# A change to a kernel

A Trainium2 kernel in Tile for eight cores. Each change is traced through the code before it is run; then its result is given, and at the end why.

## The inputs

From the reference program:

~~~python
D_MODEL = 2048
BATCH = 1
SEQ = 256
DEPTH = 2
N_A_LAYERS = DEPTH // 2
N_B_LAYERS = DEPTH - N_A_LAYERS
N_META = 16
D_FF = 4 * D_MODEL
GDN_HEAD_DIM = 128
GDN_QK_HEADS = D_MODEL // 128
GDN_V_HEADS = 2 * GDN_QK_HEADS
GDN_QK_DIM = GDN_QK_HEADS * GDN_HEAD_DIM
GDN_V_DIM = GDN_V_HEADS * GDN_HEAD_DIM
GDN_CONV_DIM = 2 * GDN_QK_DIM + GDN_V_DIM
GDN_IN_DIM = GDN_CONV_DIM + GDN_V_DIM + 2 * GDN_V_HEADS
GDN_CONV_K = 4
CHUNK = 64
DIFF_HEADS = D_MODEL // 256
DIFF_QK_DIM = 128
DIFF_V_DIM = 2 * DIFF_QK_DIM
DIFF_Q_DIM = DIFF_HEADS * 2 * DIFF_QK_DIM
DIFF_KV_DIM = DIFF_Q_DIM + DIFF_HEADS * DIFF_V_DIM
ROT_DIM = DIFF_QK_DIM // 4
ROPE_THETA = 500000.0
Q_BLOCK = 128
EPS = 1e-6
kernel_name = 'yoco_gdn_diffattn_hybrid'
_drawn_inputs = setup_float32
def setup_float32(seed: int = 0) -> dict:
    key = jax.random.key(0)
    ks = jax.random.split(key, 17)
    f32 = jnp.float32
    def dense(k, shape, fan_in):
        return jax.random.normal(k, shape, f32) * fan_in ** -0.5
    def gain(k, shape):
        return 1.0 + 0.05 * jax.random.normal(k, shape, f32)
    x = jax.random.normal(ks[0], (BATCH, SEQ, D_MODEL), f32)
    meta_tokens = jax.random.normal(ks[1], (N_META, D_MODEL), f32)
    norm_gains = gain(ks[2], (DEPTH, 4, D_MODEL))
    mlp_w_up = dense(ks[3], (DEPTH, D_MODEL, D_FF), D_MODEL)
    mlp_w_down = dense(ks[4], (DEPTH, D_FF, D_MODEL), D_FF)
    gdn_w_in = dense(ks[5], (N_A_LAYERS, D_MODEL, GDN_IN_DIM), D_MODEL)
    gdn_conv_w = dense(ks[6], (N_A_LAYERS, GDN_CONV_K, GDN_CONV_DIM), GDN_CONV_K)
    gdn_a_log = jnp.log(jax.random.uniform(ks[7], (N_A_LAYERS, GDN_V_HEADS), f32, 1.0, 16.0))
    dt = jnp.exp(jax.random.uniform(ks[8], (N_A_LAYERS, GDN_V_HEADS), f32,
                                    math.log(1e-3), math.log(1e-1)))
    gdn_dt_bias = dt + jnp.log(-jnp.expm1(-dt))
    gdn_o_norm = gain(ks[9], (N_A_LAYERS, GDN_HEAD_DIM))
    gdn_w_out = dense(ks[10], (N_A_LAYERS, GDN_V_DIM, D_MODEL), GDN_V_DIM)
    kv_norm = gain(ks[11], (D_MODEL,))
    w_kv = dense(ks[12], (D_MODEL, DIFF_KV_DIM), D_MODEL)
    diff_w_q = dense(ks[13], (N_B_LAYERS, D_MODEL, DIFF_Q_DIM), D_MODEL)
    diff_lambda = 0.1 * jax.random.normal(ks[14], (N_B_LAYERS, 4, DIFF_QK_DIM), f32)
    diff_subln = gain(ks[15], (N_B_LAYERS, DIFF_V_DIM))
    diff_w_o = dense(ks[16], (N_B_LAYERS, DIFF_HEADS * DIFF_V_DIM, D_MODEL), DIFF_HEADS * DIFF_V_DIM)
    return {'x': x, 'meta_tokens': meta_tokens, 'norm_gains': norm_gains,
            'mlp_w_up': mlp_w_up, 'mlp_w_down': mlp_w_down,
            'gdn_w_in': gdn_w_in, 'gdn_conv_w': gdn_conv_w, 'gdn_a_log': gdn_a_log,
            'gdn_dt_bias': gdn_dt_bias, 'gdn_o_norm': gdn_o_norm, 'gdn_w_out': gdn_w_out,
            'kv_norm': kv_norm, 'w_kv': w_kv, 'diff_w_q': diff_w_q, 'diff_lambda': diff_lambda,
            'diff_subln': diff_subln, 'diff_w_o': diff_w_o}
def setup_float32(seed=0):
    import zlib
    import numpy as np
    out = dict(_drawn_inputs(seed))
    spreads = {}
    factors = {'diff_lambda': 14.21}
    for name, (base, spread) in spreads.items():
        noise = np.random.default_rng([zlib.crc32(name.encode()), seed]).standard_normal(out[name].shape)
        drawn = base * np.exp(spread * noise) if base else spread * noise
        out[name] = __import__('jax').numpy.asarray(drawn.astype(out[name].dtype))
    for name, factor in factors.items():
        out[name] = (out[name] * factor).astype(out[name].dtype)
    return out
def setup_inputs():
    return {k: jnp.asarray(v).astype(jnp.bfloat16) for k, v in setup_float32(0).items()}
~~~

## The kernel

This version passes the check below. Parts that the changes do not touch are left out, as marked.

~~~python
import math
import ml_dtypes
import numpy as np
import concourse.bass as bass
from concourse import mybir
BF = mybir.dt.bfloat16
F32 = mybir.dt.float32
ALU = mybir.AluOpType
ACTF = mybir.ActivationFunctionType
AX = mybir.AxisListType
ALL8 = ("core_a", "core_b", "hbm")
GROUPS = [list(range(8))]
D = 2048
KT = 16
EPS = 1e-6
NEG = -1e30
LAMBDA_INIT = 0.8 - 0.6 * math.exp(-0.3)
NMETA = 16
LTOT = 272
RING = 37
def input_shard_spec():
    return {
        "mlp_w_up": (None, None, ALL8),
        "mlp_w_down": (None, ALL8, None),
        "gdn_w_out": (None, ALL8, None),
        "gdn_a_log": (None, ALL8),
        "gdn_dt_bias": (None, ALL8),
        "diff_w_q": (None, None, ALL8),
        "diff_w_o": (None, ALL8, None),
    }
def _slot_positions(s):
    if s == 0:
        return np.array([p for r in range(8) for p in [2 * r, 2 * r + 1] + [16 + 16 * r + j for j in range(16)]])
    return np.arange(144, 272)
# ... lines 35 to 52 left out
    pm = np.zeros((128, 32))
# ... lines 54 to 63 left out
    names.append([k for k in t if k not in names[0] + names[1]])
# ... lines 65 to 80 left out
def kernel(tc, ins, outs):
    nc = tc.nc
    out = outs[0]
    V, A, G, T, SY = nc.vector, nc.scalar, nc.gpsimd, nc.tensor, nc.sync
# ... lines 85 to 90 left out
    with es:
        P = es.enter_context(tc.sbuf_pool(name="per", bufs=1))
        W = es.enter_context(tc.sbuf_pool(name="wring", bufs=RING))
        S2 = es.enter_context(tc.sbuf_pool(name="scr", bufs=2))
        PM = es.enter_context(tc.psum_pool(name="pmm", bufs=3))
        PG = es.enter_context(tc.psum_pool(name="pg", bufs=5))
        PN = PG
        def st(shape, dt, name):
            return P.tile(shape, dt, name=name)
        SHARE = {
# ... lines 101 to 109 left out
        def sc(shape, dt, tag):
            if tag not in SHARE:
                return S2.tile(shape, dt, name=tag, tag=tag)
            w = 576 if dt == BF else 288
            t = S2.tile([128, w], dt, name=tag, tag=SHARE[tag])
            n = int(np.prod(shape[1:]))
            v = t[0 : shape[0], 0:n]
            return v if len(shape) == 2 else v.rearrange("p (a b) -> p a b", a=shape[1])
        def bank(pool, shape, dt=F32):
            tag = pool.name if hasattr(pool, "name") and isinstance(pool.name, str) else "b"
            t = pool.tile([128, 512] if dt == F32 else [128, 1024], dt, name="bank_%s" % ("f" if dt == F32 else "h"), tag="bank")
            return t
        def pview(pool, p, dims, dt=F32):
            t = bank(pool, None, dt)
            n = int(np.prod(dims))
            v = t[0:p, 0:n]
            if len(dims) == 2:
                return v.rearrange("p (a b) -> p a b", a=dims[0])
            if len(dims) == 3:
                return v.rearrange("p (a b c) -> p a b c", a=dims[0], b=dims[1])
            return v
        def bc(ap, axis, n):
            shape = list(ap.shape)
            shape.insert(axis, n)
            return ap.unsqueeze(axis).to_broadcast(shape)
        rr = [0]
        def evac(o, i):
            rr[0] += 1
            if rr[0] % 2:
                A.copy(o, i)
            else:
                V.tensor_copy(o, i)
        A.preload_act_table_set("natural_log_exp_and_others")
# ... lines 143 to 145 left out
        def rsqrt(o, i, e=0, scale=1.0):
            p = o.shape[0]
            shape = list(o.shape)
            n = int(np.prod(shape[1:]))
            t = S2.tile([128, 512], F32, name="lnt", tag="lnt")[0:p, 0:n]
            if len(shape) == 3:
                t = t.rearrange("p (a b) -> p a b", a=shape[1])
            A.activation(t, i, ACTF.Ln, bias=epsc[0:p, e : e + 1], scale=scale)
            A.activation(o, t, ACTF.Exp, scale=-0.5)
        xin = ins["x"]
        meta = ins["meta_tokens"]
        CH = [(0, 16), (16, 128), (144, 128)]
        def wraw():
            return W.tile([128, 1024], BF, name="wu", tag="wu")
        ct = [st([128, b.shape[1]], BF, "ct%d" % i) for i, b in enumerate(big)]
        x_t = []
        for src in (xin[0, 0:128, :], meta[:, :], xin[0, 128:256, :]):
            n = src.shape[0]
            hs_ = [wraw(), wraw()]
            for i in range(2):
                SY.dma_start(out=hs_[i][0:n, :], in_=src[:, i * 1024 : i * 1024 + 1024])
            if not x_t:
                SY.dma_start(out=ct[0][:], in_=big_d[0][:, :])
            x_t.append(hs_)
        x_t = [x_t[1], x_t[0], x_t[2]]
        def C(name, p=128, n=None):
            i, o, w = off[name]
            return ct[i][0:p, o : o + (w if n is None else n)]
        rows1 = st([128, 128], BF, "rows1")
        G.dma_start(out=rows1[:], in_=ins["norm_gains"].rearrange("l g (k f) -> (l g k) f", f=128))
        rows2 = st([64, 128], BF, "rows2")
        cw = ins["gdn_conv_w"]
        gpid = nc.gpsimd.partition_id()
        r0 = 0
        for base, per in ((0, 256), (2048, 256), (4096, 512)):
            nt = per // 128
            for tap in range(4):
                G.dma_start(
                    out=rows2[r0 + tap * nt : r0 + (tap + 1) * nt, :],
                    in_=cw[0, tap, bass.ds(gpid * per + base, per)].rearrange("(a f) -> a f", f=128),
                )
            r0 += 4 * nt
        G.dma_start(out=rows2[32:33, :], in_=ins["gdn_o_norm"][:, :])
        G.dma_start(out=rows2[33:35, :], in_=ins["diff_subln"].rearrange("o (k f) -> (o k) f", f=128))
        G.dma_start(out=rows2[35:51, :], in_=ins["kv_norm"].rearrange("(k f) -> k f", f=128))
        albc = st([128, 4], BF, "albc")
        dtbc = st([128, 4], BF, "dtbc")
        G.dma_start(out=albc[:], in_=ins["gdn_a_log"][0, :].partition_broadcast(128))
        G.dma_start(out=dtbc[:], in_=ins["gdn_dt_bias"][0, :].partition_broadcast(128))
        rope = st([32, 544], F32, "rope")
        lamt = st([128, 512], BF, "lamt")
        win = ins["gdn_w_in"]
        wba = st([128, KT, 8], BF, "wba")
        def wunit(src):
            t = W.tile([128, 1024], BF, name="wu", tag="wu")
            a = src.shape[1]
            SY.dma_start(out=t[:].rearrange("p (a b) -> p a b", a=a), in_=src)
            return t
        def wcols256(w2d, c0):
            units = []
            for u in range(4):
                src = w2d[u * 512 : (u + 1) * 512, c0].rearrange("(k p) c -> p k c", p=128)
                units.append(wunit(src))
            return lambda k, j: units[k // 4][:, (k % 4) * 256 + j * 128 : (k % 4) * 256 + j * 128 + 128]
        def transpose_rows(rows, n, name):
            ps = pview(PN, 128, [n], BF)
            T.transpose(ps, rows[0:n, :], C("ident", n, n))
            o = st([128, n], F32, name)
            V.tensor_copy(o[:], ps)
            return o
        qk_w = [wcols256(win[0], bass.ds(pid * 256 + 0, 256))]
        SY.dma_start(out=ct[1][:], in_=big_d[1][:, :])
        for j, base in ((0, 12288), (4, 12320)):
            SY.dma_start(
                out=wba[:, :, j : j + 4],
                in_=win[0, :, bass.ds(pid * 4 + base, 4)].rearrange("(k p) c -> p k c", p=128),
            )
        qk_w.append(wcols256(win[0], bass.ds(pid * 256 + 2048, 256)))
        gt = transpose_rows(rows1, 128, "gt")
        g2 = transpose_rows(rows2, 51, "g2")
        def gain(l, g):
            o = (l * 4 + g) * 16
            return gt[:, o : o + 16]
        kvn = g2[:, 35:51]
        subg = st([128, 2], F32, "subg")
        V.tensor_scalar(subg[:], g2[:, 33:35], 1.0 - LAMBDA_INIT, None, ALU.mult)
        onh = g2[:, 32:33]
        cvh = g2[:, 0:32]
        def conv_tap(tile, tap):
            if tile < 2:
                c = 0 + tap * 2 + tile
            elif tile < 4:
                c = 8 + tap * 2 + (tile - 2)
            else:
                c = 16 + tap * 4 + (tile - 4)
            return cvh[:, c : c + 1]
        dg = []
        for i, tg_ in enumerate(("mact0", "mact1", "recv0_0", "recv0_1")):
            dt_ = S2.tile([128, 2, 4, 128], BF, name="dg", tag=tg_, bufs=1)
            for j in range(2):
                for tap in range(4):
                    G.tensor_scalar(dt_[:, j, tap, :], C("ident"), conv_tap(2 * i + j, tap), None, ALU.mult)
            dg.append(dt_)
        def silu(o, i, n):
            e = sc([128, 2, 144], F32, "sg0")[:, :, 0:n]
            A.activation(e, i, ACTF.Exp, scale=-1.0)
            V.tensor_scalar(e, e, 1e15, None, ALU.min)
            A.activation(e, e, ACTF.Ln, bias=1.0)
            sg = sc([128, 2, 144], BF, "sg1")[:, :, 0:n]
            A.activation(sg, e, ACTF.Exp, scale=-1.0)
            V.tensor_tensor(o, i, sg, ALU.mult)
        hnS = [
            S2.tile([128, KT, 144], BF, name="hnA", tag="hx0", bufs=1),
            S2.tile([128, KT, 128], BF, name="hnB", tag="hx1", bufs=1),
        ]
        for ci in (1, 0, 2):
            c0, n = CH[ci]
            hn0, h0 = (hnS[1], 0) if ci == 2 else (hnS[0], c0)
            xt = x_t[ci]
            ss = sc([128, 2], F32, "ss")
            xs = [wraw(), wraw()]
            A.activation(xs[0][0:n, :], xt[0][0:n, :], ACTF.Square, accum_out=ss[0:n, 0:1])
            V.scalar_tensor_tensor(xs[1][0:n, :], xt[1][0:n, :], 1.0, xt[1][0:n, :], ALU.mult, ALU.mult, accum_out=ss[0:n, 1:2])
# ... lines 269 to 273 left out
            for q in range(4):
                ps = pview(PG, 128, [4, n], BF)
                for k in range(4):
                    kk = q * 4 + k
                    T.transpose(ps[:, k, :], xs[kk // 8][0:n, (kk % 8) * 128 : (kk % 8) * 128 + 128], C("ident", n, n))
                if q % 2 == 0 or n < 128:
                    V.tensor_tensor(hn0[:, q * 4 : q * 4 + 4, h0 : h0 + n], ps, bc(gain(0, 0)[:, q * 4 : q * 4 + 4], 2, n), ALU.mult)
                else:
                    for k in range(4):
                        kk = q * 4 + k
                        A.activation(hn0[:, kk, h0 : h0 + n], ps[:, k, :], ACTF.Copy, scale=gain(0, 0)[:, kk : kk + 1])
        ba = pview(PN, 128, [3, 8])
        for ci, c0 in enumerate((0, 16, 144)):
            for k in range(KT):
                T.matmul(ba[:, ci, :], hnS[ci // 2][:, k, (16 if ci == 1 else 0) : (16 if ci == 1 else 0) + 128], wba[:, k, :], start=(k == 0), stop=(k == KT - 1))
        th = st([128, 3, 4], F32, "bth")
        A.activation(th[:], ba[:, :, 0:4], ACTF.Exp, scale=-1.0)
        V.tensor_scalar(th[:], th[:], 1e30, 1.0, ALU.min, ALU.add)
        V.reciprocal(th[:], th[:])
        nbeta = st([128, 3, 4], F32, "nbeta")
        V.tensor_scalar(nbeta[:], th[:], -1.0, None, ALU.mult)
        aa = st([128, 3, 4], F32, "aa")
        V.tensor_tensor(aa[:], ba[:, :, 4:8], bc(dtbc[:], 1, 3), ALU.add)
        ab = st([128, 3, 4], F32, "ab")
        V.scalar_tensor_tensor(ab[:], aa[:], -1.0, aa[:], ALU.mult, ALU.min)
# ... lines 299 to 303 left out
        V.tensor_tensor(aa[:], aa[:], ab[:], ALU.add)
        V.tensor_tensor(aa[:], aa[:], bc(ea[:], 1, 3), ALU.mult)
        ghl = st([128, 2, 3, 4], BF, "ghl")
        V.tensor_scalar(ghl[:, 0], aa[:], -1.0, None, ALU.mult)
        V.scalar_tensor_tensor(ghl[:, 1], aa[:], -1.0, ghl[:, 0], ALU.mult, ALU.subtract)
        STR = [(0, 144, 18, [0, 1]), (144, 128, 16, [2])]
        pc = st([128, 8, 3 + LTOT], BF, "pc")
        V.memset(pc[:, :, 0:3], 0.0)
        sl = [st([128, 8, 144], BF, "slA"), st([128, 8, 128], BF, "slB")]
        kqn = [st([128, 2, 2, 144], BF, "kqA"), st([128, 2, 2, 128], BF, "kqB")]
        gz = [st([128, 4, 144], BF, "gzA"), st([128, 4, 128], BF, "gzB")]
        def proj(s, w, ti):
            s0, n = STR[s][0], STR[s][1]
            ps = pview(PM, 128, [2, n])
            for j in range(2):
                for k in range(KT):
                    T.matmul(ps[:, j, :], w(k, j), hnS[s][:, k, :], start=(k == 0), stop=(k == KT - 1))
            return ps
        def conv(s, w, ti):
            s0, n = STR[s][0], STR[s][1]
            ps = proj(s, w, ti)
            A.copy(pc[:, ti : ti + 2, 3 + s0 : 3 + s0 + n], ps)
            cp = pview(PG, 128, [2, n])
            for j in range(2):
                for tap in range(4):
                    T.matmul(cp[:, j, :], dg[ti // 2][:, j, tap, :], pc[:, ti + j, s0 + tap : s0 + tap + n], start=(tap == 0), stop=(tap == 3))
            silu(sl[s][:, ti : ti + 2, :], cp, n)
        def l2(s, ti):
            n = STR[s][1]
            isq = ti == 0
            src = sl[s][:, ti : ti + 2, :]
            sq = sc([128, 2, 144], BF, "l2sq")
            A.activation(sq[:, :, 0:n], src, ACTF.Square)
            ps = pview(PG, 128, [2, n])
            T.matmul(ps, C("o128" if isq else "one"), sq[:, :, 0:n], start=True, stop=True)
            r = sc([128, 2, 144], BF, "l2r")
            rsqrt(r[:, :, 0:n], ps, 1 if isq else 0)
            V.tensor_tensor(kqn[s][:, :, 1 if isq else 0, :], src, r[:, :, 0:n], ALU.mult)
        pre = {0: {}, 1: {}, 2: {}}
        def halves(dst, src):
            A.copy(dst[:, 0:2], src[:, 0:2])
            V.tensor_copy(dst[:, 2:4], src[:, 2:4])
        def pre_decay(ci):
            c0, n = CH[ci]
            u = pre[ci]
            g_ = lambda hl, h: ghl[0:n, hl, ci, h : h + 1]
            gr = pview(PG, 128, [4, n])
            for h in range(4):
                for hl in range(2):
                    T.matmul(gr[:, h, :], g_(hl, h).to_broadcast([n, 128]), C("U", n, n), start=(h == 0 and hl == 0), stop=(h == 3 and hl == 1))
            eg = st([128, 4, n], BF, "eg%d" % ci)
            A.activation(eg[:], gr, ACTF.Exp)
            e = pview(PG, n, [4, n])
            T.matmul(e, C("ident", n, n), bc(C("mneg", n, n), 1, 4), start=True, stop=False)
            for hl in range(2):
                T.matmul(e, C("nU", n, n), bc(ghl[0:n, hl, ci, :], 2, n), start=False, stop=False)
            for h in range(4):
                for hl in range(2):
                    T.matmul(e[:, h, :], g_(hl, h).to_broadcast([n, n]), C("U", n, n), start=False, stop=(h == 3 and hl == 1))
            d = st([128, 4, n], BF, "dm%d" % ci)
            A.activation(d[0:n], e, ACTF.Exp)
            bm = st([128, 4, n], BF, "bm%d" % ci)
            for h in range(4):
                G.tensor_scalar(bm[0:n, h, :], C("Ustrict", n, n), nbeta[0:n, ci, h : h + 1], None, ALU.mult)
            dl = st([128, 4], F32, "dl%d" % ci)
            V.tensor_copy(dl[0:n], d[0:n, :, n - 1])
            u["d"], u["eg"], u["bm"], u["dl"] = d, eg, bm, dl
        def pre_inv(s, ci):
            c0, n = CH[ci]
            o = c0 - STR[s][0]
            u = pre[ci]
            d = u["d"]
            kk = pview(PG, n, [2, 2, n])
            for h in range(2):
                T.matmul(kk[:, h, 0], kqn[s][:, h, 0, o : o + n], kqn[s][:, h, 0, o : o + n], start=True, stop=True)
            km = sc([128, 4, 128], BF, "km")
            X = sc([128, 4, 128], BF, "xx")[0:n, :, 0:n]
            for h in range(2):
                hh = slice(2 * h, 2 * h + 2)
                V.tensor_tensor(km[0:n, hh, 0:n], bc(kk[:, h, 0], 1, 2), d[0:n, hh, :], ALU.mult)
            V.tensor_tensor(X, km[0:n, :, 0:n], u["bm"][0:n], ALU.mult)
            xtp = pview(PG, n, [4, n], BF)
            for h in range(4):
                T.transpose(xtp[:, h, :], X[:, h, :], C("ident", n, n))
            XT = sc([128, 4, 128], BF, "xxt")[0:n, :, 0:n]
            halves(XT, xtp)
            yield
            levels = []
            b = 2
            while b < n:
                levels.append(b)
                b *= 2
            if ci == 0:
                pmt = S2.tile([128, 3, 4, n], BF, name="pm0", tag="pm0", bufs=1)
                pm = [pmt[0:n, i] for i in range(3)]
            else:
                tags = [("send0", 2), ("send1", 2), ("recv1_%d" % (ci - 1), 1)]
                pts = [S2.tile([128, 2, 4, 128], BF, name="pm", tag=t_, bufs=b_) for t_, b_ in tags]
                pm = [pts[i // 2][0:n, i % 2] for i in range(6)]
            t1 = sc([128, 4, n], BF, "tw%d" % ci)[0:n]
            t1t = sc([128, 4, n], BF, "twt%d" % ci)[0:n]
            V.tensor_tensor(t1, X, bc(C("lv1", n, n), 1, 4), ALU.mult)
            V.tensor_tensor(t1, t1, bc(C("ident", n, n), 1, 4), ALU.add)
            for i, b in enumerate(levels):
                G.tensor_tensor(pm[i], XT, bc(C("lvT%d" % b, n, n), 1, 4), ALU.mult)
            V.tensor_tensor(t1t, XT, bc(C("lv1T", n, n), 1, 4), ALU.mult)
            V.tensor_tensor(t1t, t1t, bc(C("ident", n, n), 1, 4), ALU.add)
            Wt, WtT = t1, t1t
            yield
            for i, b in enumerate(levels):
                last = b * 2 >= n
                up = pview(PG, n, [4, n])
                for h in range(4):
                    T.matmul(up[:, h, :], pm[i][:, h, :], Wt[:, h, :], start=True, stop=True)
                um = sc([128, 4, n], BF, "um%d" % ci)[0:n]
                halves(um, up)
                tp = pview(PG, n, [4, n])
                T.matmul(tp, C("ident", n, n), Wt, start=True, stop=False)
                for h in range(4):
                    T.matmul(tp[:, h, :], WtT[:, h, :], um[:, h, :], start=False, stop=(h == 3))
                if last:
                    nw = st([128, 4, n], BF, "wt%d" % ci)[0:n]
                else:
                    nw = sc([128, 4, n], BF, "tw%d" % ci)[0:n]
                halves(nw, tp)
                if not last:
                    tpt = pview(PG, n, [4, n])
                    T.matmul(tpt, C("ident", n, n), WtT, start=True, stop=False)
                    for h in range(4):
                        T.matmul(tpt[:, h, :], um[:, h, :], WtT[:, h, :], start=False, stop=(h == 3))
                    nwt = sc([128, 4, n], BF, "twt%d" % ci)[0:n]
                    halves(nwt, tpt)
                    WtT = nwt
                Wt = nw
                yield
            u["W"] = Wt
        def pre_rest(s, ci):
            c0, n = CH[ci]
            o = c0 - STR[s][0]
            u = pre[ci]
            d, eg = u["d"], u["eg"]
            ke = st([128, 4, n], BF, "ke%d" % ci)
            qe = st([128, 4, n], BF, "qe%d" % ci)
            for h in range(2):
                hh = slice(2 * h, 2 * h + 2)
                if ci:
                    V.tensor_tensor(ke[:, hh, :], bc(kqn[s][:, h, 0, o : o + n], 1, 2), eg[:, hh, :], ALU.mult)
                    G.tensor_tensor(qe[:, hh, :], bc(kqn[s][:, h, 1, o : o + n], 1, 2), eg[:, hh, :], ALU.mult)
            if ci < 2:
                ktp = pview(PG, n, [2, 128], BF)
                for h in range(2):
                    T.transpose(ktp[:, h, :], kqn[s][:, h, 0, o : o + n], C("ident"))
                kts = st([128, 4, 128], BF, "kts%d" % ci)
                for h in range(4):
                    if h % 2:
                        A.activation(kts[0:n, h, :], ktp[:, h // 2, :], ACTF.Copy, scale=u["dl"][0:n, h : h + 1])
                    else:
                        V.tensor_scalar(kts[0:n, h, :], ktp[:, h // 2, :], u["dl"][0:n, h : h + 1], None, ALU.mult)
                u["kts"] = kts
            aq = st([128, 4, n], BF, "aq%d" % ci)
            qk = pview(PG, n, [2, n])
            for h in range(2):
                T.matmul(qk[:, h], kqn[s][:, h, 0, o : o + n], kqn[s][:, h, 1, o : o + n], start=True, stop=True)
                V.tensor_tensor(aq[0:n, 2 * h : 2 * h + 2, :], bc(qk[:, h], 1, 2), d[0:n, 2 * h : 2 * h + 2, :], ALU.mult)
            u["qe"], u["ke"], u["aq"] = qe, ke, aq
        def zproj(s, w, hi):
            n = STR[s][1]
            ps = proj(s, w, None)
            silu(gz[s][:, hi : hi + 2, :], ps, n)
        oT = [st([128, 4, 8, 18], BF, "oTA"), st([128, 4, 8, 16], BF, "oTB")]
        state = [None, None]
        def run_core(s, ci):
            c0, n = CH[ci]
            o = c0 - STR[s][0]
            u = pre[ci]
            S, Ss = state
            u["S"] = S
            rp = pview(PG, n, [4, 128])
            for h in range(4):
                T.matmul(rp[:, h, :], sl[s][:, 4 + h, o : o + n], C("nident"), start=True, stop=(S is None))
                if S is not None:
                    T.matmul(rp[:, h, :], u["ke"][:, h, :], S[:, h, :], start=False, stop=True)
            r = sc([128, 4, 128], BF, "gr")
            halves(r[0:n], rp)
            vp = pview(PG, n, [4, 128])
            for h in range(4):
                T.matmul(vp[:, h, :], u["W"][:, h, :], r[0:n, h, :], start=True, stop=True)
            vn = st([128, 4, 128], BF, "vn%d" % ci)
            V.tensor_tensor(vn[0:n, 0:2], vp[:, 0:2], bc(nbeta[0:n, ci, 0:2], 2, 128), ALU.mult)
            for h in (2, 3):
                A.activation(vn[0:n, h, :], vp[:, h, :], ACTF.Copy, scale=nbeta[0:n, ci, h : h + 1])
            u["vn"] = vn
            if ci < 2:
                sp = pview(PG, 128, [4, 128])
                if S is not None:
                    T.matmul(sp, C("ident"), Ss[:], start=True, stop=False)
                for h in range(4):
                    T.matmul(sp[:, h, :], u["kts"][0:n, h, :], vn[0:n, h, :], start=(S is None), stop=(S is None or h == 3))
                Sn = st([128, 4, 128], BF, "S%d" % ci)
                halves(Sn, sp)
                if ci == 0:
                    Ss = st([128, 4, 128], BF, "Ss")
                    for h in range(4):
                        V.tensor_scalar(Ss[:, h, :], Sn[:, h, :], pre[1]["eg"][:, h, 127:128], None, ALU.mult)
                state[0], state[1] = Sn, Ss
        def run_out(s, ci):
            c0, n = CH[ci]
            o = c0 - STR[s][0]
            u = pre[ci]
            S, vn = u["S"], u["vn"]
            op = pview(PG, 128, [4, n])
            for h in range(4):
                if S is not None:
                    T.matmul(op[:, h, :], S[:, h, :], u["qe"][:, h, :], start=True, stop=False)
                T.matmul(op[:, h, :], vn[0:n, h, :], u["aq"][0:n, h, :], start=(S is None), stop=True)
            sq = sc([128, 4, 128], BF, "osq")
            A.activation(sq[:, :, 0:n], op, ACTF.Square)
            tg = sc([128, 4, 128], BF, "otg")
            V.scalar_tensor_tensor(tg[:, :, 0:n], op, onh, gz[s][:, :, o : o + n], ALU.mult, ALU.mult)
            np_ = pview(PG, 128, [4, n])
            T.matmul(np_, C("od128"), sq[:, :, 0:n], start=True, stop=True)
            rr_ = sc([128, 4, 128], BF, "orr")
            rsqrt(rr_[:, :, 0:n], np_)
            if ci == 0:
                dst = oT[s][:, :, :, 0:2]
                w = 2
            elif ci == 1:
                dst = oT[s][:, :, :, 2:18]
                w = 16
            else:
                dst = oT[s][:, :, :, :]
                w = 16
            V.tensor_tensor(
                dst,
                tg[:, :, 0:n].rearrange("p h (r t) -> p h r t", t=w),
                rr_[:, :, 0:n].rearrange("p h (r t) -> p h r t", t=w),
                ALU.mult,
            )
        for ci in range(3):
            pre_decay(ci)
        for s in (0, 1):
            for blk, ti in ((0, 0), (1, 2)):
                conv(s, qk_w[blk], ti)
                l2(s, ti)
        for _ in pre_inv(0, 0):
            pass
        live = [pre_inv(0, 1), pre_inv(1, 2)]
        while live:
            live = [g for g in live if next(g, 1) != 1]
        pre_rest(0, 0)
        pre_rest(0, 1)
        pre_rest(1, 2)
        v_w = [wcols256(win[0], bass.ds(pid * 512 + 4096 + 256 * b, 256)) for b in range(2)]
        for s in (0, 1):
            for b in range(2):
                conv(s, v_w[b], 4 + 2 * b)
            for ci in STR[s][3]:
                run_core(s, ci)
        SY.dma_start(out=ct[2][:], in_=big_d[2][:, :])
        z_w = [wcols256(win[0], bass.ds(pid * 512 + 8192 + 256 * b, 256)) for b in range(2)]
        for s in (0, 1):
            for b in range(2):
                zproj(s, z_w[b], 2 * b)
            for ci in STR[s][3]:
                run_out(s, ci)
        SY.dma_start(out=rope[:], in_=rope_d[:, :])
        SY.dma_start(out=lamt[:], in_=ins["diff_lambda"].rearrange("o a b -> (o a b)").partition_broadcast(128))
        h_own = [st([128, KT, 18], F32, "hA"), st([128, KT, 16], F32, "hB")]
        for s in (0, 1):
            nt = STR[s][2]
            for q in range(2):
                xo = wraw()
                cols = slice(q * 1024, q * 1024 + 1024)
                if s == 0:
                    SY.dma_start(out=xo[0:2, :], in_=meta[bass.ds(pid * 2, 2), cols])
                    SY.dma_start(out=xo[2:18, :], in_=xin[0, bass.ds(pid * 16, 16), cols])
                else:
                    SY.dma_start(out=xo[0:16, :], in_=xin[0, bass.ds(pid * 16 + 128, 16), cols])
                ps = pview(PN, 128, [8, nt], BF)
                for k in range(8):
                    T.transpose(ps[:, k, :], xo[0:nt, k * 128 : (k + 1) * 128], C("ident", nt, nt))
                V.tensor_copy(h_own[s][:, q * 8 : q * 8 + 8, :], ps)
        def row_parallel(s, nt, w, nk, rhs, send):
            n = 8 * nt
            per = 512 // n
            for half in range(2):
                o = 0
                while o < 8:
                    m = min(per, 8 - o)
                    ps = pview(PM, 128, [m, n])
                    for j in range(m):
# ... lines 595 to 600 left out
        def bcast_r(r, nt):
            return bc(r, 1, KT)
        def rms(x_sb, nt):
            sq = sc([128, KT, 18], BF, "nsq")
            A.activation(sq[:, :, 0:nt], x_sb, ACTF.Square)
            ps = pview(PN, 128, [nt])
            for k in range(KT):
                T.matmul(ps, C("od2048"), sq[:, k, 0:nt], start=(k == 0), stop=(k == KT - 1))
            r = sc([128, 18], F32, "nr")
            rsqrt(r[:, 0:nt], ps)
            return r[:, 0:nt]
        cnt = [0]
        def sublayer(s, nt, produce, gpost, gpre, hsl, final=False):
            cnt[0] += 1
            tagn = "%d" % cnt[0]
            send = [S2.tile([128, 8, 8, 18], BF, name="send", tag="send%d" % i) for i in range(2)]
            send = [t[:, :, :, 0:nt] if nt == 18 else t[:].rearrange("p r o t -> p (r o t)")[:, 0 : 64 * nt].rearrange("p (r o t) -> p r o t", r=8, o=8) for t in send]
            recv = [S2.tile([128, 8, 8 * nt], BF, name="recv", tag="recv%d_%d" % (s, i), bufs=1) for i in range(2)]
            if final:
                hx = S2.tile([128, 2, 1024], BF, name="hxf", tag="hx%d" % s, bufs=1)
                hs = [S2.tile([128, 128], BF, name="hsf", tag="hsf%d" % q) for q in range(2)]
            else:
                hx = S2.tile([128, 8, KT * nt], BF, name="hx", tag="hx%d" % s, bufs=1)
                hs = S2.tile([128, KT * nt], BF, name="hs", tag="hs%d" % s)
            with tc.collective(replica_groups=GROUPS, shared_outs=[recv[0][:], recv[1][:], hx[:]], sems=4 if final else 3, stream="s%d" % s) as cc:
                m = pview(PN, 128, [KT, nt])
                for half in produce(send):
                    inc = cc.remote_dma_broadcast_einops(
# ... lines 629 to 631 left out
                for half in range(2):
                    for r in range(8):
                        T.matmul(
                            m[:, half * 8 : half * 8 + 8, :], C("ident"), recv[half][:, r, :],
                            start=(r == 0), stop=(r == 7),
                        )
                r1 = rms(m, nt)
                mg = sc([128, KT, 18], F32, "mg")[:, :, 0:nt]
                V.tensor_tensor(mg, m, bc(gpost, 2, nt), ALU.mult)
                V.tensor_tensor(mg, mg, bcast_r(r1, nt), ALU.mult)
                h = hsl
# ... lines 643 to 652 left out
                else:
# ... lines 654 to 656 left out
                    for q in range(2):
                        T.transpose(tp[:, q, :], hb[:, q * 8 : q * 8 + 8, :], C("ident"))
                    A.copy(hs[0][:], tp[:, 0])
                    V.tensor_copy(hs[1][:], tp[:, 1])
                if final:
                    for q in range(2):
                        inc = cc.remote_dma_broadcast_einops(hx[:, q, :], hs[q][:].rearrange_multi_partition("(k t) f -> k t f", k=8), remote_sem=cc.sems[2 + q], repeat="R k t f -> S (R t) (k f)")
                        cc.wait_inc(cc.sems[2 + q], inc, acquire=[hx[:, q, :]])
                else:
                    inc = cc.remote_dma_broadcast_einops(hx[:], hs[:], remote_sem=cc.sems[2], repeat="R p f -> S p R f")
                    cc.wait_inc(cc.sems[2], inc, acquire=[hx[:]])
            return hx
        def wrows(w2d, nk):
            units = {}
            for half in range(2):
                for k in range(nk):
                    units[half, k] = wunit(w2d[k * 128 : (k + 1) * 128, half * 1024 : half * 1024 + 1024].unsqueeze(1))
            return lambda k, o: units[o // 8, k][:, (o % 8) * 128 : (o % 8) * 128 + 128]
        def wup(w2d):
            units = [wunit(w2d[k * 128 : (k + 1) * 128, :].unsqueeze(1)) for k in range(KT)]
            return lambda k, o: units[k][:, o * 128 : o * 128 + 128]
        def hxk(hx, nt, k):
            return hx[:].rearrange("p r (k t) -> p r k t", k=KT)[:, :, k, :]
        wo_w = wrows(ins["gdn_w_out"][0], 4)
        hx = [None, None]
        for s in (0, 1):
            nt = STR[s][2]
            def prod(send, s=s, nt=nt):
                yield from row_parallel(s, nt, wo_w, 4, lambda k: oT[s][:, k], send)
            hx[s] = sublayer(s, nt, prod, gain(0, 1), gain(0, 2), h_own[s][:])
        def mlp(l, nts, gpost, gpre, hsl, final=False):
            uw = wup(ins["mlp_w_up"][l])
            dw = wrows(ins["mlp_w_down"][l], 8)
            res = []
            acts = []
            for s in (0, 1):
                nt = nts[s]
                n = 8 * nt
                act = S2.tile([128, 8, n], BF, name="mact", tag="mact%d" % s, bufs=1)
                per = 512 // n
                o = 0
                while o < 8:
                    m = min(per, 8 - o)
                    ps = pview(PM, 128, [m, n])
                    for j in range(m):
# ... lines 702 to 707 left out
                    o += m
                acts.append(act)
            for s in (0, 1):
                def prod(send, s=s):
                    yield from row_parallel(s, nts[s], dw, 8, lambda k: acts[s][:, k, :], send)
                res.append(sublayer(s, nts[s], prod, gpost, gpre, hsl[s], final))
            return res
        hx = mlp(0, (18, 16), gain(0, 3), None, [h_own[0][:], h_own[1][:]])
        lamp = st([128, 2, 128], F32, "lamp")
        lv = lamt[:].rearrange("p (a b c) -> p a b c", a=2, b=2)
        V.tensor_tensor(lamp[:], lv[:, :, 0, :], lv[:, :, 1, :], ALU.mult)
        lams = st([128, 2], F32, "lams")
        V.tensor_reduce(lams[:], lamp[:], AX.X, ALU.add)
        A.activation(lams[:], lams[:], ACTF.Exp)
        nlam = st([128, 1], F32, "nlam")
        V.tensor_tensor(nlam[:], lams[:, 1:2], lams[:, 0:1], ALU.subtract)
        V.tensor_scalar(nlam[:], nlam[:], -LAMBDA_INIT, None, ALU.add)
        def fold(blocks, gains):
            return blocks
        def wcols_folded(w2d, c0, gn):
            units = []
            for u in range(4):
                src = w2d[u * 512 : (u + 1) * 512, c0].rearrange("(k p) c -> p k c", p=128)
                t = wunit(src)
                tv = t[:].rearrange("p (k c) -> p k c", k=4)
                G.tensor_tensor(tv, tv, bc(gn[:, u * 4 : u * 4 + 4], 2, 256), ALU.mult)
                units.append(t)
            return lambda k, j: units[k // 4][:, (k % 4) * 256 + j * 128 : (k % 4) * 256 + j * 128 + 128]
        wkv = ins["w_kv"]
        k_w = wcols_folded(wkv, bass.ds(pid * 256, 256), kvn)
        q_w = wcols_folded(ins["diff_w_q"][0], slice(0, 256), gain(1, 0))
        v_w2 = wcols_folded(wkv, bass.ds(pid * 256 + 2048, 256), kvn)
        wo2 = wrows(ins["diff_w_o"][0], 2)
        kTs = [st([128, 2, 144], BF, "kTA"), st([128, 2, 128], BF, "kTB")]
        vts = []
        RO = [(0, 144), (288, 416)]
        h1 = [h_own[0][:, :, 2:18], h_own[1][:]]
        def roped(s, nt, w, q_only, dst):
            t0 = 18 - nt if s == 0 else 0
            n = 8 * nt
            ps = pview(PM, 128, [2, n])
            hv = hx[s][:].rearrange("p r (k t) -> p r k t", k=KT)
            full = 18 if s == 0 else 16
            for j in range(2):
                for k in range(KT):
# ... lines 753 to 765 left out
        for s in (0, 1):
# ... lines 767 to 769 left out
            qT = S2.tile([128, 2, 128], BF, name="qT", tag="qT")
# ... lines 771 to 776 left out
            A.copy(vT[:, :, 0:n], ps)
            tiles = [(0, 128), (128, 16)] if s == 0 else [(0, 128)]
            for o, m in tiles:
                vp = pview(PG, m, [256], BF)
                for j in range(2):
                    T.transpose(vp[:, j * 128 : (j + 1) * 128], vT[:, j, o : o + m], C("ident"))
                vt = st([128, 256], BF, "vt%d_%d" % (s, o))
                V.tensor_copy(vt[0:m, :], vp)
                vts.append((s, o, m, vt))
            nk = 144 if s == 0 else 272
            ex = sc([128, 2, 272], F32, "ex")
            mx = sc([128, 2], F32, "mx")
            sm = sc([128, 2], F32, "sm")
            for mp in range(2):
                sp = pview(PG, 128, [nk])
                if s == 0:
                    T.matmul(sp, C("ident"), C("mA"), start=True, stop=False)
                    T.matmul(sp, qT[:, mp, :], kTs[0][:, mp, :], start=False, stop=True)
                else:
                    T.matmul(sp[:, 0:144], qT[:, mp, :], kTs[0][:, mp, :], start=True, stop=True)
                    T.matmul(sp[:, 144:272], C("ident"), C("mB"), start=True, stop=False)
                    T.matmul(sp[:, 144:272], qT[:, mp, :], kTs[1][:, mp, :], start=False, stop=True)
                V.tensor_reduce(mx[:, mp : mp + 1], sp, AX.X, ALU.max)
# ... lines 800 to 826 left out
            oa = S2.tile([128, 2, 128], BF, name="oa", tag="oa")
            for j in range(2):
                V.scalar_tensor_tensor(oa[:, j, :], op[:, j, :], subg[:, j : j + 1], ar[:], ALU.mult, ALU.mult)
            def prod(send, oa=oa, s=s):
                yield from row_parallel(s, 16, wo2, 2, lambda k: oa[:, k, :], send)
# ... lines 832 to 836 left out
~~~

## The check

Each version is built for the chip and then run in the instruction-level simulator with its race detector on. The run must end, and the outputs must be finite and agree with the reference within bounds. A version can fail by a data race, a semaphore race, a deadlock, NaN or inf, wrong values, a read of memory that it has not written, or a refusal by the build. The simulator fills memory that was never written with NaN and refuses most reads of bytes that still belong to an earlier tile. Tile gives a tile its slot at its first write; tiles of one tag take their slots in the order in which the code first writes them, while other ready work may be reordered; a deadlock over slots is found when the kernel is built.

## Change 1, to the kernel above

~~~diff
--- before.py
+++ after.py
@@ -172,22 +172,17 @@
             i, o, w = off[name]
             return ct[i][0:p, o : o + (w if n is None else n)]
         rows1 = st([128, 128], BF, "rows1")
-        G.dma_start(out=rows1[:], in_=ins["norm_gains"].rearrange("l g (k f) -> (l g k) f", f=128))
-        rows2 = st([64, 128], BF, "rows2")
+        rows2 = st([1, 128], BF, "rows2")
+        rows3 = st([32, 128], BF, "rows3")
         cw = ins["gdn_conv_w"]
         gpid = nc.gpsimd.partition_id()
+        G.dma_start(out=rows1[:], in_=ins["norm_gains"].rearrange("l g (k f) -> (l g k) f", f=128))
+        cvr = wraw()[0:4, :]
         r0 = 0
         for base, per in ((0, 256), (2048, 256), (4096, 512)):
-            nt = per // 128
-            for tap in range(4):
-                G.dma_start(
-                    out=rows2[r0 + tap * nt : r0 + (tap + 1) * nt, :],
-                    in_=cw[0, tap, bass.ds(gpid * per + base, per)].rearrange("(a f) -> a f", f=128),
-                )
-            r0 += 4 * nt
-        G.dma_start(out=rows2[32:33, :], in_=ins["gdn_o_norm"][:, :])
-        G.dma_start(out=rows2[33:35, :], in_=ins["diff_subln"].rearrange("o (k f) -> (o k) f", f=128))
-        G.dma_start(out=rows2[35:51, :], in_=ins["kv_norm"].rearrange("(k f) -> k f", f=128))
+            G.dma_start(out=cvr[:, r0 : r0 + per], in_=cw[0, :, bass.ds(gpid * per + base, per)])
+            r0 += per
+        G.dma_start(out=rows2[0:1, :], in_=ins["gdn_o_norm"][:, :])
         albc = st([128, 4], BF, "albc")
         dtbc = st([128, 4], BF, "dtbc")
         G.dma_start(out=albc[:], in_=ins["gdn_a_log"][0, :].partition_broadcast(128))
@@ -222,30 +217,24 @@
             )
         qk_w.append(wcols256(win[0], bass.ds(pid * 256 + 2048, 256)))
         gt = transpose_rows(rows1, 128, "gt")
-        g2 = transpose_rows(rows2, 51, "g2")
+        g2 = transpose_rows(rows2, 1, "g2")
         def gain(l, g):
             o = (l * 4 + g) * 16
             return gt[:, o : o + 16]
-        kvn = g2[:, 35:51]
-        subg = st([128, 2], F32, "subg")
-        V.tensor_scalar(subg[:], g2[:, 33:35], 1.0 - LAMBDA_INIT, None, ALU.mult)
-        onh = g2[:, 32:33]
-        cvh = g2[:, 0:32]
+        onh = g2[:, 0:1]
+        cvp = pview(PN, 128, [8, 4], BF)
+        for t in range(8):
+            T.transpose(cvp[:, t, :], cvr[:, t * 128 : t * 128 + 128], C("ident", 4, 4))
+        cvh = st([128, 8, 4], F32, "cvh")
+        V.tensor_copy(cvh[:], cvp)
         def conv_tap(tile, tap):
-            if tile < 2:
-                c = 0 + tap * 2 + tile
-            elif tile < 4:
-                c = 8 + tap * 2 + (tile - 2)
-            else:
-                c = 16 + tap * 4 + (tile - 4)
-            return cvh[:, c : c + 1]
-        dg = []
-        for i, tg_ in enumerate(("mact0", "mact1", "recv0_0", "recv0_1")):
-            dt_ = S2.tile([128, 2, 4, 128], BF, name="dg", tag=tg_, bufs=1)
+            return cvh[:, tile, tap : tap + 1]
+        dg = {}
+        def make_diag(i):
+            dg[i] = S2.tile([128, 2, 4, 128], BF, name="dg", tag=("mact0", "mact1", "recv0_0", "recv0_1")[i], bufs=1)
             for j in range(2):
                 for tap in range(4):
-                    G.tensor_scalar(dt_[:, j, tap, :], C("ident"), conv_tap(2 * i + j, tap), None, ALU.mult)
-            dg.append(dt_)
+                    V.tensor_scalar(dg[i][:, j, tap, :], C("ident"), conv_tap(2 * i + j, tap), None, ALU.mult)
         def silu(o, i, n):
             e = sc([128, 2, 144], F32, "sg0")[:, :, 0:n]
             A.activation(e, i, ACTF.Exp, scale=-1.0)
@@ -364,7 +353,7 @@
             A.activation(d[0:n], e, ACTF.Exp)
             bm = st([128, 4, n], BF, "bm%d" % ci)
             for h in range(4):
-                G.tensor_scalar(bm[0:n, h, :], C("Ustrict", n, n), nbeta[0:n, ci, h : h + 1], None, ALU.mult)
+                V.tensor_scalar(bm[0:n, h, :], C("Ustrict", n, n), nbeta[0:n, ci, h : h + 1], None, ALU.mult)
             dl = st([128, 4], F32, "dl%d" % ci)
             V.tensor_copy(dl[0:n], d[0:n, :, n - 1])
             u["d"], u["eg"], u["bm"], u["dl"] = d, eg, bm, dl
@@ -404,11 +393,14 @@
             t1t = sc([128, 4, n], BF, "twt%d" % ci)[0:n]
             V.tensor_tensor(t1, X, bc(C("lv1", n, n), 1, 4), ALU.mult)
             V.tensor_tensor(t1, t1, bc(C("ident", n, n), 1, 4), ALU.add)
-            for i, b in enumerate(levels):
-                G.tensor_tensor(pm[i], XT, bc(C("lvT%d" % b, n, n), 1, 4), ALU.mult)
+            def mk(i):
+                if i < len(levels):
+                    V.tensor_tensor(pm[i], XT, bc(C("lvT%d" % levels[i], n, n), 1, 4), ALU.mult)
+            mk(0)
             V.tensor_tensor(t1t, XT, bc(C("lv1T", n, n), 1, 4), ALU.mult)
             V.tensor_tensor(t1t, t1t, bc(C("ident", n, n), 1, 4), ALU.add)
             Wt, WtT = t1, t1t
+            mk(1)
             yield
             for i, b in enumerate(levels):
                 last = b * 2 >= n
@@ -435,6 +427,7 @@
                     halves(nwt, tpt)
                     WtT = nwt
                 Wt = nw
+                mk(i + 2)
                 yield
             u["W"] = Wt
         def pre_rest(s, ci):
@@ -448,7 +441,7 @@
                 hh = slice(2 * h, 2 * h + 2)
                 if ci:
                     V.tensor_tensor(ke[:, hh, :], bc(kqn[s][:, h, 0, o : o + n], 1, 2), eg[:, hh, :], ALU.mult)
-                    G.tensor_tensor(qe[:, hh, :], bc(kqn[s][:, h, 1, o : o + n], 1, 2), eg[:, hh, :], ALU.mult)
+                    V.tensor_tensor(qe[:, hh, :], bc(kqn[s][:, h, 1, o : o + n], 1, 2), eg[:, hh, :], ALU.mult)
             if ci < 2:
                 ktp = pview(PG, n, [2, 128], BF)
                 for h in range(2):
@@ -543,6 +536,8 @@
             pre_decay(ci)
         for s in (0, 1):
             for blk, ti in ((0, 0), (1, 2)):
+                if s == 0:
+                    make_diag(blk)
                 conv(s, qk_w[blk], ti)
                 l2(s, ti)
         for _ in pre_inv(0, 0):
@@ -556,6 +551,8 @@
         v_w = [wcols256(win[0], bass.ds(pid * 512 + 4096 + 256 * b, 256)) for b in range(2)]
         for s in (0, 1):
             for b in range(2):
+                if s == 0:
+                    make_diag(2 + b)
                 conv(s, v_w[b], 4 + 2 * b)
             for ci in STR[s][3]:
                 run_core(s, ci)
@@ -567,6 +564,8 @@
             for ci in STR[s][3]:
                 run_out(s, ci)
         SY.dma_start(out=rope[:], in_=rope_d[:, :])
+        SY.dma_start(out=rows3[0:16, :], in_=ins["kv_norm"].rearrange("(k f) -> k f", f=128))
+        SY.dma_start(out=rows3[16:18, :], in_=ins["diff_subln"].rearrange("o (k f) -> (o k) f", f=128))
         SY.dma_start(out=lamt[:], in_=ins["diff_lambda"].rearrange("o a b -> (o a b)").partition_broadcast(128))
         h_own = [st([128, KT, 18], F32, "hA"), st([128, KT, 16], F32, "hB")]
         for s in (0, 1):
@@ -722,6 +721,10 @@
         nlam = st([128, 1], F32, "nlam")
         V.tensor_tensor(nlam[:], lams[:, 1:2], lams[:, 0:1], ALU.subtract)
         V.tensor_scalar(nlam[:], nlam[:], -LAMBDA_INIT, None, ALU.add)
+        g3 = transpose_rows(rows3, 18, "g3")
+        kvn = g3[:, 0:16]
+        subg = st([128, 2], F32, "subg")
+        V.tensor_scalar(subg[:], g3[:, 16:18], 1.0 - LAMBDA_INIT, None, ALU.mult)
         def fold(blocks, gains):
             return blocks
         def wcols_folded(w2d, c0, gn):
@@ -730,7 +733,8 @@
                 src = w2d[u * 512 : (u + 1) * 512, c0].rearrange("(k p) c -> p k c", p=128)
                 t = wunit(src)
                 tv = t[:].rearrange("p (k c) -> p k c", k=4)
-                G.tensor_tensor(tv, tv, bc(gn[:, u * 4 : u * 4 + 4], 2, 256), ALU.mult)
+                for k in range(4):
+                    V.tensor_scalar(tv[:, k], tv[:, k], gn[:, u * 4 + k : u * 4 + k + 1], None, ALU.mult)
                 units.append(t)
             return lambda k, j: units[k // 4][:, (k % 4) * 256 + j * 128 : (k % 4) * 256 + j * 128 + 128]
         wkv = ins["w_kv"]
~~~

### Trace

1. The diff in order.
 (a) `rows2` shrinks to [1,128]. `rows3` [32,128] is new. `cvr = wraw()[0:4, :]` takes one more tile of tag "wu" and is filled by three G DMAs instead of twelve.
 (b) `g2` has 1 column. `cvp` is one more PG bank holding eight transposes, and `cvh` is F32 [128,8,4].
 (c) `make_diag(i)` builds the `dg` tiles lazily on V, in the same tags mact0, mact1, recv0_0, recv0_1.
 (d) `bm` and `qe` move from G to V.
 (e) `pm[i]` is written by `mk(i)` on V, two levels ahead of use.
 (f) `rows3` is loaded on SY after the z phase. `g3`, `kvn` and `subg` are made after the first `mlp`.
 (g) `wcols_folded` scales with four V `tensor_scalar` calls per unit.

2. Does `cvr` hold the right bytes, all of them? `cw` is [1,4,8192], so `cw[0, :, bass.ds(gpid * per + base, per)]` is [4, per]. Trips: r0=0, per=256 fills columns 0:256 from base 0. r0=256 fills 256:512 from base 2048. r0=512, per=512 fills 512:1024 from base 4096. All 1024 columns of partitions 0 to 3 are written. Tiles 0,1 are q, 2,3 are k, 4 to 7 are v, which is the old `conv_tap` split. `r0 += per` closes coverage.

3. Do the transposes land correctly? `T.transpose(cvp[:, t, :], cvr[:, t * 128 : t * 128 + 128], C("ident", 4, 4))` takes [4,128] to [128,4]. The output is BF at byte 8t of the bank, for t=0 up to t=7 at byte 56. The Trainium skill's PSUM page says a transpose of 2-byte elements writes pairs as 4-byte words, and is exact where each run is even and starts on a 4-byte boundary. Four elements at 8t satisfy that. It also says such a transpose clears bits and overwrites, with bytes elsewhere in the bank kept, so earlier slices survive. `V.tensor_copy(cvh[:], cvp)` reads exactly the 32 written columns. `cvh[:, tile, tap : tap + 1]` is a [128,1] F32 pointer scalar. Correct.

4. Is the one-column transpose of `rows2` legal? The input is [1,128], the identity [1,1], and the output [128,1] BF at byte 0. An odd count only zeroes the half-word after the last element, per the same rule; here that is column 1, which nobody reads, since `V.tensor_copy(o[:], ps)` reads one column. The row is written by `G.dma_start(out=rows2[0:1, :], ...)`. `onh = g2[:, 0:1]` is [128,1], as its use in `run_out` needs.

5. Can the extra "wu" tile jam the ring of 37? First writes in order: x 6, `cvr` 1, `qk_w` 8, `xs` 6, `v_w` 8, `z_w` 8, making 37; then `xo` is the 38th. It needs one freed slot. The x tiles are last read while making `xs`, and `cvr` is last read by the transposes; both depend on nothing later. The order of later tiles is unchanged. No cycle arises.

6. Do the `dg` tiles exist before their reads? For s=0, blk=0, `make_diag(0)` precedes `conv(0, ..., 0)`, which reads `dg[0]`; blk=1 makes `dg[1]` for ti=2. In the v loop, b=0 makes `dg[2]` and ti=4 gives 4//2=2; b=1 makes `dg[3]` for ti=6. For s=1 the same four are read without being remade. The loop bodies write all eight [128,128] blocks. `C("ident")` is bf16 in SBUF and the scalar is F32: legal on V.

7. Does a later `dg[2]` collide with another user of recv0_0? `pm` for ci=1,2 uses `recv1_0` and `recv1_1`, not `recv0_*`. The next printed user is `recv` in `sublayer`, after `conv` of s=1. The last reads of `dg` are unchanged, so the collective's reuse condition is too. The SHARE table is partly left out and is not guessed at.

8. Is `pm[i]` ready at each level? For n=128 levels are 2,4,8,16,32,64: six. Before the first yield `mk(0)` and `mk(1)` run. Trip i=0 reads `pm[0]`, then `mk(2)`; trip 3 reads `pm[3]`, then `mk(5)`; trip 5 reads `pm[5]`, and `mk(7)` does nothing by `if i < len(levels)`. For n=16 there are three levels, and `mk(2)` after trip 0 covers the last. Each generator has its own `levels`, `pm` and `XT`, so interleaving does not mix them. The constant name `levels[i]` matches the old b.

9. Could the longer life of `XT` deadlock? `XT` is tag "xxt", perhaps shared through SHARE, with two slots; ci=1 and ci=2 may hold both until `mk(5)`. If a tile such as `um` waited on that slot, the release needs `mk(2)` to `mk(5)`. Those read only `XT` and a constant. They write tiles of send1 and recv1, whose slots suffice: two bufs for the two generators, and one each for `recv1_%d`. None depends on `um` or `nw`, so they are ready work that can go first. No cycle is seen in the printed lines.

10. Operands moved to V: `bm` is a `tensor_scalar` with F32 scalar over `[0:n]`; `qe` and `pm` are `tensor_tensor` with both SBUF inputs starting at partition 0. The Trainium skill's VectorE page warns of hangs where two SBUF inputs start in different quadrants; here both start in quadrant 0. The broadcast inputs are not outputs.

11. Are `kvn` and `subg` read before they exist? `rows3[0:16]` and `rows3[16:18]` are both DMA-written, and `transpose_rows(rows3, 18, "g3")` reads 18 rows. `kvn` is first read in the printed lines by `wcols_folded`, after `g3`; `subg` is read with `oa`, later still. The first sublayers take only `gain(...)` or None from `gt`.

12. Is the fold equal? `tv[:, k]` is [128,256] and the scalar is column `u * 4 + k`; u=0,k=0 gives 0, u=3,k=3 gives 15. The old broadcast put column u*4+k on the same block. The write is in place at identical addresses, so no partial overlap arises. For `q_w`, `gain(1, 0)` is columns 64:80 of `gt`. Could waiting for `g3` close a ring cycle? The `k_w` units come after `dw` in the ring, and `g3`'s bank comes after the `mlp` banks; neither `mlp` tile needs `k_w`. Closed.

13. Space: `rows3` 256 B, `cvh` 128 B and `g3` 72 B come in and `g2` loses 200 B: about 0.3 KiB per partition. The total cannot be formed from printed lines. It remains the only unclosed item.

14. Nothing found fails. The riskiest new access is `mk(i + 2)` reading `XT` late; it is closed by its writes depending only on `XT`, a constant and free `pm` slots. Small residual risk lies in the hidden SHARE table and the space total. Forecast: the check is passed.

Verdict before the run: it passes the check (chance of passing: 86 in 100).

### Result

The version passed the check.

## Why change 1 passed

A near version read memory that it had not written, or went out of bounds:

~~~text
concourse.bass_interp.WorkerFailure: Worker process crashed during simulation: 1 (exit code 1), 2 (exit code 1), 3 (exit code 1), 4 (exit code 1), 5 (exit code 1), 6 (exit code 1), 7 (exit code 1), 8 (exit code 1)
Worker 1 raised ValueError: rows2_132: access pattern [[256, 4], [1, 256]] at element offset 0, with 2-byte elements, spans bytes [0, 512) of each partition, counted from the tensor's first byte there, but the tensor's bytes there are [0, 256). On trn2 a run past the end does not wrap into the next partition: it lands on whatever is allocated after the tensor in the same one. Keep the access inside the tensor, or allocate one tensor that covers the whole range
[cut]
~~~

From that version to this one:

~~~diff
--- before.py
+++ after.py
@@ -173,18 +173,15 @@
             return ct[i][0:p, o : o + (w if n is None else n)]
         rows1 = st([128, 128], BF, "rows1")
-        rows2 = st([64, 128], BF, "rows2")
+        rows2 = st([1, 128], BF, "rows2")
         rows3 = st([32, 128], BF, "rows3")
         cw = ins["gdn_conv_w"]
         gpid = nc.gpsimd.partition_id()
         G.dma_start(out=rows1[:], in_=ins["norm_gains"].rearrange("l g (k f) -> (l g k) f", f=128))
+        cvr = wraw()[0:4, :]
         r0 = 0
         for base, per in ((0, 256), (2048, 256), (4096, 512)):
-            nt = per // 128
-            G.dma_start(
-                out=rows2[r0 : r0 + 4 * nt, :].rearrange("(t a) f -> t a f", a=nt),
-                in_=cw[0, :, bass.ds(gpid * per + base, per)].rearrange("t (a f) -> t a f", f=128),
-            )
-            r0 += 4 * nt
-        G.dma_start(out=rows2[32:33, :], in_=ins["gdn_o_norm"][:, :])
+            G.dma_start(out=cvr[:, r0 : r0 + per], in_=cw[0, :, bass.ds(gpid * per + base, per)])
+            r0 += per
+        G.dma_start(out=rows2[0:1, :], in_=ins["gdn_o_norm"][:, :])
         albc = st([128, 4], BF, "albc")
         dtbc = st([128, 4], BF, "dtbc")
@@ -221,18 +218,16 @@
         qk_w.append(wcols256(win[0], bass.ds(pid * 256 + 2048, 256)))
         gt = transpose_rows(rows1, 128, "gt")
-        g2 = transpose_rows(rows2, 33, "g2")
+        g2 = transpose_rows(rows2, 1, "g2")
         def gain(l, g):
             o = (l * 4 + g) * 16
             return gt[:, o : o + 16]
-        onh = g2[:, 32:33]
-        cvh = g2[:, 0:32]
+        onh = g2[:, 0:1]
+        cvp = pview(PN, 128, [8, 4], BF)
+        for t in range(8):
+            T.transpose(cvp[:, t, :], cvr[:, t * 128 : t * 128 + 128], C("ident", 4, 4))
+        cvh = st([128, 8, 4], F32, "cvh")
+        V.tensor_copy(cvh[:], cvp)
         def conv_tap(tile, tap):
-            if tile < 2:
-                c = 0 + tap * 2 + tile
-            elif tile < 4:
-                c = 8 + tap * 2 + (tile - 2)
-            else:
-                c = 16 + tap * 4 + (tile - 4)
-            return cvh[:, c : c + 1]
+            return cvh[:, tile, tap : tap + 1]
         dg = {}
         def make_diag(i):
~~~

The place most easily broken is the convolution-weight load, where twelve per-tap DMAs become three. The near version merged them with `rows2[r0 : r0 + 4 * nt, :].rearrange("(t a) f -> t a f", a=nt)`. At nt=2 the message prints the result: `[[256, 4], [1, 256]]`, bytes [0, 512) of a tensor with 256 bytes in each partition. The dimension `a` was meant to reach the next partition, but it became part of a run along one partition.

The rule is in the message and in the Trainium skill's DMA page: on the SBUF side only dim 0 selects partitions, and a run past the row's end does not wrap.

This version puts the tap in dim 0 and the channels along the free dimension: `out=cvr[:, r0 : r0 + per]`, with `cvr = wraw()[0:4, :]`. The slices are 0:256, 256:512 and 512:1024 of a row of 1024 bf16 elements, so the last ends at byte 2048 of 2048. Eight transposes of [4, 128] then move channels onto partitions, and `cvh[:, tile, tap : tap + 1]` reads them in the new order. The original kernel was protected by its inner tap loop: each DMA wrote whole `rows2` rows with partitions in dim 0.

The trace in hindsight. Step 2 decided it: its three trips put the bytes in partitions 0 to 3 and columns 0 to 1023. It gave no rule on runs past a row's end, and step 14 ranked `mk(i + 2)` as riskier than the load that the near run shows failing. Step 13 is false in "the only unclosed item": the left-out SHARE table also stayed open, as steps 7 and 9 show and step 14 says. Its byte figures recount: 256 + 128 + 72 - 200 = 256 B. Step 8 is false in "Before the first yield": `pre_inv` already yields after `halves(XT, xtp)`, so `mk(0)` and `mk(1)` run between the first and the second yield; they still precede the level loop, so its conclusion holds. The ring count in step 5 recounts to 37. Step 5's last read of the x tiles rested partly on left-out lines, and step 9's sharing on the left-out table. The pass settles space and slot deadlock for this build, and the values in the simulator; the chip is not run.

To carry over. When several row-wise DMAs into SBUF are merged into one, check that only dim 0 of the SBUF access pattern steps partitions and that every later run ends inside the tile's row.
